# A change to a kernel

A Trainium2 kernel in Tile. Each change is traced through the code before it is run; then its result is given, and at the end why.

## The inputs

From the reference program:

~~~python
D_MODEL = 2048
BATCH = 1
SEQ = 512
DEPTH = 2
N_MIXERS = 2
N_RET_LAYERS = (DEPTH + 1) // 2
N_MLA_LAYERS = DEPTH // 2
EPS = 1e-6
ROPE_BASE = 10000.0
BLOCK = 128
RET_HEADS = 8
RET_DK = D_MODEL // RET_HEADS
RET_DV = 2 * RET_DK
RET_WIDTH = RET_HEADS * RET_DV
RET_QK = RET_HEADS * RET_DK
RET_IN = 2 * RET_QK + 2 * RET_WIDTH
MLA_HEADS = 16
MLA_NOPE = 128
MLA_ROPE = 64
MLA_V = 128
MLA_Q_RANK = 512
MLA_KV_RANK = 512
MLA_WIDTH = MLA_HEADS * MLA_V
MLA_IN = MLA_Q_RANK + MLA_KV_RANK + MLA_ROPE + MLA_WIDTH
kernel_name = "hybrid_retention_mla_adaln"
_drawn_inputs = setup_inputs
def setup_inputs(seed: int = 0) -> dict:
    key = jax.random.key(seed)
    ks = jax.random.split(key, 18)
    def w(k, shape, fan_in, gain=1.0):
        return jax.random.normal(k, shape, jnp.float32) * (gain * fan_in ** -0.5)
    def gain(k, shape):
        return 1.0 + 0.05 * jax.random.normal(k, shape, jnp.float32)
    x = jax.random.normal(ks[0], (BATCH, SEQ, D_MODEL), jnp.float32)
    c = jax.random.normal(ks[1], (BATCH, D_MODEL), jnp.float32)
    start = jax.random.randint(ks[2], (BATCH, 1), 0, 1024, dtype=jnp.int32)
    positions = start + jnp.arange(SEQ, dtype=jnp.int32)[None, :]
    return {
        "x": x,
        "c": c,
        "positions": positions,
        "ada_w": w(ks[3], (DEPTH, D_MODEL, 3 * D_MODEL), D_MODEL, 0.5),
        "ada_b": 0.01 * jax.random.normal(ks[4], (DEPTH, 3 * D_MODEL), jnp.float32),
        "norm_g": gain(ks[5], (DEPTH, D_MODEL)),
        "ret_w_in": w(ks[6], (N_RET_LAYERS, D_MODEL, RET_IN), D_MODEL),
        "ret_gn_g": gain(ks[7], (N_RET_LAYERS, RET_WIDTH)),
        "ret_w_out": w(ks[8], (N_RET_LAYERS, RET_WIDTH, D_MODEL), RET_WIDTH),
        "mla_w_in": w(ks[9], (N_MLA_LAYERS, D_MODEL, MLA_IN), D_MODEL),
        "mla_q_norm_g": gain(ks[10], (N_MLA_LAYERS, MLA_Q_RANK)),
        "mla_w_uq": w(ks[11], (N_MLA_LAYERS, MLA_Q_RANK, MLA_HEADS * (MLA_NOPE + MLA_ROPE)), MLA_Q_RANK),
        "mla_kv_norm_g": gain(ks[12], (N_MLA_LAYERS, MLA_KV_RANK)),
        "mla_w_ukv": w(ks[13], (N_MLA_LAYERS, MLA_KV_RANK, MLA_HEADS * (MLA_NOPE + MLA_V)), MLA_KV_RANK),
        "mla_w_out": w(ks[14], (N_MLA_LAYERS, MLA_WIDTH, D_MODEL), MLA_WIDTH),
        "final_norm_g": gain(ks[15], (D_MODEL,)),
    }
def setup_inputs(seed=0):
    import zlib
    import numpy as np
    out = dict(_drawn_inputs(seed))
    spreads = {}
    factors = {'ada_b': 5.757,
     'norm_g': 2.897,
     'ret_gn_g': 5.685,
     'mla_q_norm_g': 8.0,
     'mla_kv_norm_g': 8.0}
    for name, (base, spread) in spreads.items():
        noise = np.random.default_rng([zlib.crc32(name.encode()), seed]).standard_normal(out[name].shape)
        drawn = base * np.exp(spread * noise) if base else spread * noise
        out[name] = jnp.asarray(drawn.astype(out[name].dtype))
    for name, factor in factors.items():
        out[name] = (out[name] * factor).astype(out[name].dtype)
    return out
~~~

## The kernel

This version passes the check below. Parts that the changes do not touch are left out, as marked.

~~~python
import math
from contextlib import ExitStack, contextmanager
import concourse.bass as bass
import concourse.tile as tile
from concourse import mybir
from concourse.masks import make_causal_mask, make_identity
from concourse._compat import with_exitstack
F32 = mybir.dt.float32
F32R = mybir.dt.float32r
I32 = mybir.dt.int32
AF = mybir.ActivationFunctionType
ALU = mybir.AluOpType
AX = mybir.AxisListType
P = 128
T = 512
NT = T // P
D = 2048
KD = D // P
EPS = 1e-6
RH = 8
MH = 16
# ... lines 22 to 62 left out
):
    nc = tc.nc
    PE, ACT, DVE, POOL = nc.tensor, nc.scalar, nc.vector, nc.gpsimd
    x = x[0]
    w_ret_in, w_ret_out = ret_w_in[0], ret_w_out[0]
    w_mla_in, w_uq, w_ukv, w_mla_out = mla_w_in[0], mla_w_uq[0], mla_w_ukv[0], mla_w_out[0]
    base = ctx.enter_context(tc.tile_pool(name="base", bufs=1))
    psum = ctx.enter_context(tc.tile_pool(name="psum", bufs=4, space=bass.MemoryType.PSUM))
    dram = ctx.enter_context(tc.tile_pool(name="dram", bufs=1, space=bass.MemoryType.DRAM))
# ... lines 72 to 75 left out
    sg2_d = dram.tile([D, T], F32, name="sg2_d")
    o2_d = dram.tile([D, T], F32, name="o2_d")
    c_d = dram.tile([1, D], F32, name="c_d")
    def big(name, dt=F32R):
        return base.tile([P, 2, T], dt, tag="big", bufs=16, name=name)
    def k4(name, dt=F32R):
        return base.tile([P, 2, T], dt, tag="k4", bufs=8, name=name)
    def k4b(name, dt=F32R):
        return base.tile([P, 2, T], dt, tag="k4b", bufs=4, name=name)
    def tmp(name, shape=(P, T)):
        return base.tile(list(shape), F32, tag="tmp", bufs=6, name=name)
    def acc(name):
        return psum.tile([P, T], F32, tag="acc", bufs=4, name=name)
    def aux(name):
        return psum.tile([P, T], F32, tag="aux", bufs=4, name=name)
    def small(name, n=1):
        return base.tile([P, n], F32, tag="small", bufs=24, name=name)
    ident = base.tile([P, P], F32, name="ident")
    make_identity(nc, ident)
    mask = base.tile([P, P], F32, name="mask")
    make_causal_mask(nc, mask, mask_val=-1e30)
# ... lines 97 to 103 left out
        DVE.tensor_scalar(out=v, in0=src, scalar1=mul, scalar2=EPS, op0=ALU.mult, op1=ALU.add)
        r = small(f"{name}_r", n)
        POOL.tensor_tensor(out=r, in0=v, in1=mhalf[:, :n], op=ALU.pow)
        return r
    def split(src, hi, lo):
        ACT.copy(hi, src)
        DVE.tensor_sub(lo, src, hi.bitcast(F32))
    def load_w(parts, a, b, name, later=None, where=None):
        raw = base.tile([P, a, b], F32, tag="raw", bufs=3, name=f"{name}_raw")
        for dst, src in parts:
            nc.sync.dma_start(dst(raw), src)
        where = where or (("whi", 3), ("wlo", 3))
        hi, lo = (
            base.tile([P, a, b], F32R, tag=tag, bufs=n, name=f"{name}_{p}") for p, (tag, n) in zip(("hi", "lo"), where)
        )
# ... lines 119 to 123 left out
    def rows(w, u, n, c0, cn):
        return w[u * n * P : (u + 1) * n * P, c0 : c0 + cn].rearrange("(k p) n -> p k n", p=P)
    def whole(raw):
        return raw
    def mm3(o, lhs, rhs, first, last, seeded=False):
        PE.matmul(o, lhs[0], rhs[0], start=first and not seeded, stop=False, skip_group_check=seeded)
        PE.matmul(o, lhs[0], rhs[1], start=False, stop=False, skip_group_check=seeded)
        return PE.matmul(o, lhs[1], rhs[0], start=False, stop=last, skip_group_check=seeded)
    def chunk(units, banks, lhs, rhs, evac, tail=1, order=None, seeded=False):
        nu, nb = len(units), len(banks)
        order = order or range(nb)
        def emit(w, kts, ki, b, first, last):
            mm3(banks[b], lhs(w, ki, kts[ki], b), rhs(w, ki, kts[ki], b), first, last, seeded)
        for ui, (load, kts) in enumerate(units[: nu - tail]):
            w = load()
            steps = [(ki, b) for ki in range(len(kts)) for b in order]
            if ui == 0:
                steps = [(ki, b) for b in order for ki in range(len(kts))]
            for ki, b in steps:
                emit(w, kts, ki, b, ui == 0 and ki == 0, False)
            yield
        ws = [(load(), kts) for load, kts in units[nu - tail :]]
        for b in range(nb):
            for ti, (w, kts) in enumerate(ws):
                for ki in range(len(kts)):
                    emit(w, kts, ki, b, nu == tail and ti == 0 and ki == 0, ti == tail - 1 and ki == len(kts) - 1)
            evac(b, banks[b])
        yield
    def run(gen, n=None, each=None):
        i = 0
        while n is None or i < n:
            if each is not None:
                each(i)
            if next(gen, StopIteration) is StopIteration:
                return
            i += 1
    def w_block(w, ki, b):
        return w[0][:, ki, b * P : (b + 1) * P], w[1][:, ki, b * P : (b + 1) * P]
    def w_row(w, ki):
        return w[0][:, ki, :], w[1][:, ki, :]
    def act_row(t):
        return t[:, 0, :], t[:, 1, :]
    def act_block(t, b):
        return t[:, 0, b * P : (b + 1) * P], t[:, 1, b * P : (b + 1) * P]
# ... lines 168 to 173 left out
    qn_c, kvn_c = vcol[:, 128:132], vcol[:, 132:136]
# ... lines 175 to 193 left out
        ACT.activation(hf, src, AF.Identity, bias=bi, scale=sc)
# ... lines 195 to 198 left out
        pos_i = base.tile([P, T], I32, tag="tmp", bufs=6, name=f"{name}_pi")
# ... lines 200 to 203 left out
        DVE.tensor_scalar(out=r, in0=r, scalar1=rt[:, col : col + 1], scalar2=None, op0=ALU.mult)
        magic = 1.5 * 2.0**23
        DVE.tensor_scalar(out=k, in0=r, scalar1=1.0 / (2 * math.pi), scalar2=magic, op0=ALU.mult, op1=ALU.add)
        DVE.tensor_scalar(out=k, in0=k, scalar1=-magic, scalar2=None, op0=ALU.add)
        yield
        DVE.tensor_scalar(out=kh, in0=k, scalar1=magic * 2048, scalar2=None, op0=ALU.add)
        DVE.tensor_scalar(out=kh, in0=kh, scalar1=-magic * 2048, scalar2=None, op0=ALU.add)
# ... lines 211 to 213 left out
        for _ in range(4):
# ... lines 215 to 221 left out
        DVE.tensor_scalar(out=r, in0=r, scalar1=lim, scalar2=-lim, op0=ALU.min, op1=ALU.max)
        DVE.scalar_tensor_tensor(out=k, in0=r, scalar=-1.0, in1=r, op0=ALU.mult, op1=ALU.max)
        yield
        ACT.activation(sin, r, AF.Sin)
        ACT.activation(cos, k, AF.Sin, bias=rt[:, 3:4], scale=-1.0)
# ... lines 227 to 229 left out
    def head_units(w, n_units, c0, cn, name, kn=2):
        return [
            (
                lambda u=u: load_w([(whole, rows(w, u, kn, c0, cn))], kn, cn, f"{name}_{u}"),
                [u * kn + i for i in range(kn)],
            )
            for u in range(n_units)
        ]
# ... lines 238 to 256 left out
        cn = 384 if kind == "g" else 512
        tags = (("k4b", 4), ("k4b", 4)) if kind == "g" else (("whi", 3), ("wlo", 3))
        raw = base.tile([P, 2, cn], F32, tag="raw", bufs=3, name=f"{kind}0_{u}_raw")
        c0 = {"v": 4096, "g": 8192}.get(kind)
        for dst, src in qk_parts(0, u) if kind == "qk" else [(whole, rows(w_ret_in, u, 2, c0, cn))]:
# ... lines 262 to 309 left out
        for late in (False, True):
# ... lines 311 to 313 left out
        lhs, rhs = first_sets[kind][1](loaded[kind, kt // 2], kt, b)
        passes = [(0, 0), (0, 1), (1, 0)]
        low = passes.pop(2 if kind == "v" else 1)
# ... lines 317 to 326 left out
    A_, V_, T_, S_ = (getattr(mybir.EngineType, e) for e in ("Activation", "DVE", "PE", "SP"))
    @contextmanager
    def behind(*engines):
        with ExitStack() as stack:
            for e in engines:
                ins = next((i for i in reversed(nc.cur_bb.bb.instructions) if i.engine == e), None)
                if ins is not None:
                    stack.enter_context(tc.issue_after(ins))
            yield
    def queued(fn, *args):
        with behind(A_, V_, T_, S_):
            return fn(*args)
# ... lines 339 to 359 left out
    for j, ps in enumerate(c_ps):
# ... lines 361 to 377 left out
        diags.append(l0p.tile([P, P], F32, tag="diag", bufs=4, name=f"x_diag{t}"))
        DVE.tensor_scalar(out=diags[t], in0=ident, scalar1=norm[t], scalar2=None, op0=ALU.mult)
# ... lines 380 to 392 left out
    def transpose(kt):
        ps = aux(f"xT_ps_{kt}")
        for t in range(NT):
            PE.matmul(
                ps[:, t * P : (t + 1) * P],
                xs[t][kt // 8][:, (kt % 8) // 4, (kt % 4) * P : (kt % 4 + 1) * P],
                diags[t], start=True, stop=True,
            )
        return lambda: ACT.copy(xT[kt // 2][:, kt % 2, :], ps)
    for kt in range(6):
        queued(queued(transpose, kt))
    def load_unit(u):
        here, there = ("qk", "v") if u % 2 == 0 else ("v", "qk")
# ... lines 406 to 411 left out
    late = {}
    def prepare_ahead(u, first=None):
        here, there = ("qk", "v") if u % 2 == 0 else ("v", "qk")
        low = queued(prepares[here, u])
# ... lines 416 to 420 left out
        low = queued(make_first, 2 * u)
        queued(sum_mod, 2 * u + 1, 0)
        queued(low)
        low = queued(prepares["g", u])
        late[u] = queued(prepares[there, u])
# ... lines 426 to 428 left out
        low = queued(make_first, 2 * u + 1)
# ... lines 430 to 435 left out
    low = queued(make_first, 0)
    queued(sum_mod, 1, 0)
    queued(low)
    lows = [queued(prepares[kind, 0]) for kind in ("g", "qk")]
    for low in lows:
# ... lines 441 to 447 left out
    low = queued(make_first, 1)
# ... lines 449 to 454 left out
    low = prepare_behind(1)
# ... lines 456 to 458 left out
        here, there = ("qk", "v") if u % 2 == 0 else ("v", "qk")
# ... lines 460 to 468 left out
        for kt in (2 * u, 2 * u + 1):
            queued(products, here, kt)
        for kt in ahead[:1]:
            queued(queued(transpose, kt))
        for kt in (2 * u, 2 * u + 1):
# ... lines 474 to 488 left out
        for kt in ahead[1:]:
# ... lines 490 to 494 left out
    def keep_rows(ps, dst_d, r0, name, func=AF.Identity, own=None):
# ... lines 496 to 499 left out
    def sums_tile(n, more):
        shape = [P, 2, 2, H]
        if n < 8:
            return base.tile(shape, F32R, tag="k4", bufs=8, name=f"sums_{n}")
        if n < 12:
            return base.tile(shape, F32R, tag="k4b", bufs=4, name=f"sums_{n}")
# ... lines 506 to 508 left out
        for f, kt in ((e, 2 * u), (o, 2 * u + 1)):
# ... lines 510 to 526 left out
    class Step:
        def __init__(self, load=None, prepare=None, multiply=None, follow=None, rows=0, sums=None):
            self.units = [(load, prepare)] if load else []
            self.multiply, self.follow = multiply, follow or (lambda: None)
            self.rows, self.sums = rows, sums
            self.beside = {"load": [], "form": [], "multiply": []}
    def plain_steps(nu, kn, parts, cn, name, take, n, lhs, rhs, evac, seeded=False, **kw):
        banks = {}
        def step(u):
            w = {}
            def load():
                w["raw"] = base.tile([P, kn, cn], F32, tag="raw", bufs=3, name=f"{name}_{u}_r")
                for dst, src in parts(u):
                    nc.sync.dma_start(dst(w["raw"]), src)
            def prepare():
                w["hl"] = [
                    base.tile([P, kn, cn], F32R, tag=tag, bufs=3, name=f"{name}_{u}_{tag[1]}") for tag in ("whi", "wlo")
                ]
                split(w["raw"], *w["hl"])
            def multiply():
# ... lines 547 to 552 left out
                for ki, b in order:
                    last = u == nu - 1 and ki == kn - 1
# ... lines 555 to 577 left out
    def seven_steps(h, block, form, raw_tile, part_tiles, finish, rows):
# ... lines 579 to 589 left out
        def step(second, u):
# ... lines 591 to 626 left out
            def multiply():
# ... lines 628 to 687 left out
    steps = plain_steps(
# ... lines 689 to 692 left out
    for h in range(1, RH):
        if h < 6:
            steps += plain_steps(
# ... lines 696 to 698 left out
                rows=lambda u, h=h: int(h > 1),
# ... lines 700 to 702 left out
    def later_modulation(pieces, silu_c, pool, buffers):
        n = 0
        for i, sect, part in pieces:
            name = f"mod_{i}_{sect}_{part}"
            mc = base.tile([P, 2, 8], F32, tag="mod_c", bufs=2, name=f"{name}_c")
            for b in range(8):
                for j in range(2):
# ... lines 710 to 716 left out
                    def add(aw=aw, j=j, b=b, mc=mc, what=(i, sect, part)):
                        DVE.scalar_tensor_tensor(
                            out=aw, in0=aw, scalar=1.0, in1=silu_c[j], op0=ALU.mult, op1=ALU.mult,
                            accum_out=mc[:, j, b : b + 1],
# ... lines 721 to 724 left out
    def use_modulation(i, sect, part, mc):
        both = small(f"mod_{i}_{sect}_{part}_s", 8)
# ... lines 727 to 755 left out
    def l1_tile(tag, bufs, name, shape=(P, T), dt=F32):
# ... lines 757 to 762 left out
    def rope_half(b1, b2, second, dst, name):
        cos, sin = rotary
        t1, t2 = (tmp(f"{name}_t{i}") for i in range(2))
# ... lines 766 to 769 left out
    def retention(h, own, own2=None):
        raws, sg, qk, v, s_hl, aside, ys, yn = {}, [], [], [], [], {}, [], []
# ... lines 772 to 785 left out
                sg.append(l1_tile("sg", 5, f"sg_{h}_{j}"))
                nc.sync.dma_start(sg[j], g_d[h * T + j * P : h * T + (j + 1) * P, :])
        def rope(n, j):
            dst = (own2 or own)(f"qk_{h}_{n}_{j}p")
            rope_half(raws[f"qk{n}0"], raws[f"qk{n}1"], j == 1, dst, f"rope_{h}_{n}_{j}")
            qk.append(dst)
        def scores():
            aside["s"] = []
            for m in range(NT):
                n = T - m * P
                ps = aux(f"s_{h}_{m}")
                for j in range(2):
                    q, k = qk[j], qk[2 + j]
                    mm3(ps[:, :n], act_block(k, m), (q[:, 0, m * P :], q[:, 1, m * P :]), j == 0, j == 1)
                aside["s"].append(ps)
        def decay_scores():
            for m, ps in enumerate(aside["s"]):
# ... lines 803 to 805 left out
                if m < 3:
                    dst = k4b(f"sT_{h}_{m}")
# ... lines 808 to 817 left out
        def values():
            for i in range(NT):
                ps = aux(f"y_{h}_{i}")
                for m in range(i + 1):
                    o = (i - m) * P
                    mm3(ps, (s_hl[m][0][:, o : o + P], s_hl[m][1][:, o : o + P]), act_row(v[m]), m == 0, m == i)
                ys.append(ps)
# ... lines 825 to 846 left out
        def transposes():
            aside["yT"] = []
            for j in range(4):
                ps = aux(f"yT_{h}_{j}")
                for i in range(NT):
                    PE.transpose(ps[:, i * P : (i + 1) * P], yn[i][:, j * P : (j + 1) * P], ident)
                aside["yT"].append(ps)
        def form_input():
            for j, ps in enumerate(aside["yT"]):
                if j % 2 == 0:
                    hi, lo = (big(f"o1_{p}{h}_{j}") for p in "hl")
# ... lines 858 to 886 left out
    def place(pieces, block, first):
# ... lines 888 to 894 left out
    for h in (6, 7):
        block += plain_steps(
            8, 2, qk_parts_of(h), 512, f"qk{h}", acc, 4,
            lambda w, ki, kt, b: w_block(w, ki, b), lambda w, ki, kt, b: act_row(hT[kt]),
            lambda b, ps, h=h: keep_rows(
                ps, qk_d, (4 * h + b) * P, f"qk{h}_st{b}",
                own=tmp,
# ... lines 902 to 911 left out
        kt = 4 * r + b
# ... lines 913 to 923 left out
        kt = 4 * r + b
        nc.sync.dma_start(o1_res[b, r], x_t[kt * P : (kt + 1) * P, :])
    def x1_out(r, b, half=None):
        kt = 4 * r + b
# ... lines 928 to 943 left out
    def o1_unit(n, r, u, kn, cn, where=(("whi", 3), ("wlo", 3))):
        w = []
        def load():
            w.append(base.tile([P, kn, cn], F32, tag="raw", bufs=3, name=f"o1_{n}_{r}_{u}_r"))
# ... lines 948 to 953 left out
    def o1_product(n, w, kt, ki, b, r, c0=0, cols=slice(0, T), last=False):
        a = [p[:, kt % 2, cols] for p in o1_in[n, kt // 2]]
        o = o1_banks[n, r, b][:, cols]
        first = n == 0 and kt == 0
# ... lines 958 to 962 left out
    def round_steps(n, r, done):
        res = []
        for u in range(NU1):
            w, unit = o1_unit(n, r, u, 2, T)
            step = Step()
            step.units = [unit]
            def multiply(u=u, w=w):
# ... lines 970 to 994 left out
        for r, after in zip(cols, [*cols[1:], None]):
# ... lines 996 to 999 left out
    def outs(r, blocks, half=None):
        late = None
        for b in blocks:
# ... lines 1003 to 1005 left out
            late = add
# ... lines 1007 to 1024 left out
        step.units = [[wide[0]], [wide[1]], [wide[2], wide[4]], [wide[3], wide[5]]][u]
# ... lines 1026 to 1043 left out
    def h2_pair(u, half):
        cols = slice(half * H, (half + 1) * H)
        sides = []
        for kt in (2 * u, 2 * u + 1):
# ... lines 1048 to 1054 left out
            hi, lo = (h2[kt][:, a, cols] for a in range(2))
            ACT.activation(hi, t, AF.Identity, bias=b_col[1][:, kt : kt + 1])
            sides.append((kt, t, hi, lo))
        def lows():
# ... lines 1059 to 1063 left out
    def h2_pairs(*which):
        late = None
        for u, half in which:
            lows = h2_pair(u, half)
            if late is not None:
                late()
            late = lows
# ... lines 1071 to 1082 left out
    def tail2():
# ... lines 1084 to 1092 left out
        lows = queued(h2_pair, 0, 0)
# ... lines 1094 to 1096 left out
    def tail3():
        tail_block(0, 0, 1)
        queued(out_behind, 0, 0, 1)
        lows = queued(h2_pair, 1, 0)
# ... lines 1101 to 1144 left out
    rotary2, kr = [], {}
    def l2_tile(tag, bufs, name, shape=(P, T), dt=F32):
        return pools["l2"].tile(list(shape), dt, tag=tag, bufs=bufs, name=name)
    def g2_steps(gi, **kw):
        def evac(b, ps):
            sgs = l2_tile("sg", 3, f"sgs_{gi}_{b}")
            ACT.activation(sgs, ps, AF.Silu)
            r0 = (gi * 4 + b) * P
            POOL.dma_start(sg2_d[r0 : r0 + P, :], sgs)
# ... lines 1154 to 1158 left out
    def ga_half(u, th):
# ... lines 1160 to 1163 left out
        hi, lo = ga[u].w["hl"]
# ... lines 1165 to 1172 left out
    def kr_load():
        kr["raw"] = base.tile([P, KD, 64], F32, tag="raw", bufs=3, name="kr_raw")
        nc.sync.dma_start(kr["raw"], w_mla_in[:, 1024:1088].rearrange("(k p) n -> p k n", p=P))
    def kr_prepare():
        kr["w"] = [base.tile([P, 8, 2, 64], F32R, tag="k4b", bufs=4, name=f"kr_w{i}") for i in range(2)]
# ... lines 1178 to 1187 left out
    def kr_sum():
        other, kr["sum"] = tmp("kr_other"), l2_tile("o2", 2, "kr_sum")
        for i in range(2):
            ACT.copy(other[64 * i : 64 * i + 64, :], kr["ps"][64 - 64 * i : 128 - 64 * i, :])
        DVE.tensor_add(kr["sum"], kr["ps"], other)
    def rope_quads(ps, t1, name):
        sw = tmp(f"{name}_sw")
        for qd in range(4):
            ACT.copy(sw[32 * qd : 32 * qd + 32, :], ps[32 * (qd ^ 1) : 32 * (qd ^ 1) + 32, :])
        DVE.tensor_mul(t1, ps, rotary2[0])
        DVE.tensor_mul(sw, sw, rotary2[1])
        DVE.tensor_add(t1, t1, sw)
        return t1
    def kr_rope():
        kr["f"] = rope_quads(kr["sum"], l2_tile("o2", 2, "kr_f"), "kr")
# ... lines 1203 to 1210 left out
    front = [Step() for _ in range(3)]
    steps[-1].units = ga[0].units
    front[0].units = ga[1].units
    front[1].units = ga[2].units
    front[0].multiply = front0
    front[1].multiply = lambda: (ga_half(2, 0), ga_half(0, 1), queued(h2_pairs, (3, 0), (3, 1), (4, 0)))
    front[2].multiply = lambda: (ga_half(1, 1), ga_half(2, 1), queued(h2_pairs, (4, 1), (5, 0), (5, 1)))
    steps += front + ga[3:]
    ga[3].beside["form"].append(lambda: h2_pairs((6, 0), (6, 1)))
    ga[4].beside["form"].append(lambda: h2_pairs((7, 0), (7, 1)))
    ga[6].units.append((kr_load, kr_prepare))
    ga[6].beside["multiply"].append(kr_products)
    ga[7].beside["form"].append(kr_sum)
    g1 = g2_steps(1)
    g1[0].beside["form"].append(kr_rope)
    steps += g1
    def staged2(name):
        f = [l2_tile("pp", 5, f"{name}{i}", (P, 2, H)) for i in range(2)]
        return f
    def more2(shape, name):
        return l2_tile("pt", 4, name, shape, F32R)
    for u, step in enumerate((ga[5], ga[7], g1[0], g1[2], g1[3], g1[5], g1[6], g1[7])):
        step.beside["form"].append(lambda u=u: form_sums(u, h2, sums2, staged2, more2))
    latent = {}
    def latent_rows(x_, s_, y_, m4, m5):
        for n, tag, bufs in (("q", "pp", 5), ("kv", "sg", 3)):
            latent[n] = [l2_tile(*(("pp", 5) if n == "q" or t == 3 else ("sg", 3)), f"{n}_{t}") for t in range(NT)]
        for n, ps in (("q", x_), ("kv", s_)):
            for b in range(2):
                ACT.copy(latent[n][b], ps[b])
# ... lines 1241 to 1247 stand in the diff
        latent[n, "r"] = rsqrt(ss, NT, 1.0 / 512, f"{n}_r")
    def latent_scale(n):
        for t in range(NT):
            r, v = latent[n, "r"][:, t : t + 1], latent[n][t]
            if t % 2:
                ACT.activation(v, v, AF.Identity, scale=r)
            else:
                DVE.tensor_scalar(out=v, in0=v, scalar1=r, scalar2=None, op0=ALU.mult)
    def latent_transposes(n):
        latent[n, "ps"] = []
        for j in range(4):
            ps = aux(f"{n}T_{j}")
            for t in range(NT):
                PE.transpose(ps[:, t * P : (t + 1) * P], latent[n][t][:, j * P : (j + 1) * P], ident)
            latent[n, "ps"].append(ps)
    def latent_parts(n, g_c):
        latent[n, "T"] = []
        for j, ps in enumerate(latent[n, "ps"]):
            dst = k4(f"{n}T_{j}")
            ACT.activation(dst[:, 0, :], ps, AF.Identity, scale=g_c[:, j : j + 1])
            DVE.scalar_tensor_tensor(
                out=dst[:, 1, :], in0=ps, scalar=g_c[:, j : j + 1], in1=dst[:, 0, :].bitcast(F32),
                op0=ALU.mult, op1=ALU.subtract,
            )
            latent[n, "T"].append(dst)
    wc = w_mla_in[:, 0:1024].rearrange("k (j n) -> k j n", j=2)
    turns2 = turns(
        ((lambda: pools["l2"], "bw", 2), (lambda: base, "raw", 3)),
        ((lambda: pools["l2"], ("bm", "bm"), 2), *3 * ((lambda: base, ("whi", "wlo"), 3),)),
    )
    steps += seven_steps(
        "c", lambda kt, j: wc[kt * P : (kt + 1) * P, j, :], lambda n, u, b: form(h2, sums2, n, u, b), *turns2,
# ... lines 1280 to 1291 stand in the diff
        while "l1" not in pools:
            yield None
        l1p = pools["l1"]
        yield from later_modulation([(1, 1, n) for n in range(2)], load_c(l1p, "odd1", 2), l1p, [("odd0", 2)])
        while "l2" not in pools:
            yield None
        yield from later_modulation(
            [(1, 2, n) for n in range(2)], load_c(base, "k4b", 4), pools["l2"], [("bw", 2), ("pt", 4), ("pt", 4)]
        )
    later = all_rows()
    loads = [load for step in steps for load, _ in step.units]
    fetched = []
    def prepare_for(i):
        units = steps[i].units if i < len(steps) else ()
        with behind(V_, A_):
            for _, prepare in units:
                prepare()
        return len(units)
    with behind(S_):
        for load in loads[:3]:
            load()
    n_loaded = 3
    n_prepared = prepare_for(0)
    for b in range(4):
        queued(keep_rows, qk0[b], qk_d, b * P, f"qk0_st{b}", AF.Identity, in_turn(b))
    for b in range(3):
        queued(keep_rows, g0[b], g_d, b * P, f"g0_st{b}", AF.Silu, tmp)
    for i, step in enumerate(steps):
# ... lines 1320 to 1327 left out
        with behind(S_):
            while n_loaded < min(n_prepared + 3, len(loads)):
                loads[n_loaded]()
                n_loaded += 1
            if i in (n_p, n_l2):
                pool, tables, n0 = (pools["l1"], rotary, 0) if i == n_p else (pools["l2"], rotary2, 2)
                for n, name in enumerate(("cos", "sin")):
# ... lines 1335 to 1338 left out
        n_prepared += prepare_for(i + 1)
        with behind(V_, A_):
            for form_ in step.beside["form"]:
                form_()
        with behind(T_):
            step.multiply()
        with behind(T_):
            for multiply in step.beside["multiply"]:
                multiply()
        with behind(V_, A_):
            for add in fetched:
                add()
            fetched = []
            if step.sums is not None:
                form_sums(step.sums, hT, sums1, staged1, more1)
        if i + 1 < len(steps):
            for _ in range(steps[i + 1].rows):
                with behind(S_):
                    fetched += [f for f in (next(later, None),) if f is not None]
        with behind(V_, A_, T_):
            step.follow()
    for adds in (fetched, later):
# ... lines 1361 to 1497 stand in the diff
            nc.sync.dma_start(o2_in[u], o2_d[u * 2 * P : (u + 1) * 2 * P, :].rearrange("(k p) n -> p k n", p=P))
        hi, lo = k4b(f"o2_h{r}_{u}"), k4b(f"o2_l{r}_{u}")
        split(o2_in[u], hi, lo)
        return hi, lo
    o2_split = {}
    def o2_unit(r, u, kn, cn, where=None):
        wt = load_w([(whole, rows(w_mla_out, u, kn, r * T, cn))], kn, cn, f"o2_w{r}_{u}", where=where)
        k = r, u * kn // 2
        if k not in o2_split:
            o2_split[k] = o2_parts(*k)
        return wt, o2_split[k]
    def o2_moving(w, kt, cols=slice(0, T)):
        return tuple(a[:, kt % 2, cols] for a in w[1])
    def o2_out(kt, ps, half=None):
        cols = slice(0, T) if half is None else slice(half * H, (half + 1) * H)
        if kt not in o2_res:
            tag, bufs = ("sg", 3) if kt >= 13 else ("pp", 5)
            o2_res[kt] = l2p.tile([P, T], F32, tag=tag, bufs=bufs, name=f"o2_xr{kt}")
            nc.sync.dma_start(o2_res[kt], x1_d[kt * P : (kt + 1) * P, :])
        v = x2[kt // 2][:, kt % 2, cols]
        DVE.scalar_tensor_tensor(
            out=v, in0=ps[:, cols], scalar=gate_c[1][:, kt : kt + 1], in1=o2_res[kt][:, cols],
            op0=ALU.mult, op1=ALU.add,
# ... lines 1521 to 1523 left out
        else:
            sq = tmp(f"x2_sq{kt}_{half}")[:, cols]
            ACT.activation(sq, v, AF.Square)
            DVE.tensor_add(ss2[:, cols], ss2[:, cols], sq)
        ACT.activation(v, v, AF.Identity, scale=final_c[:, kt : kt + 1])
    for r in range(2):
        run(
            chunk(
                [(lambda u=u: o2_unit(r, u, 2, T), [2 * u, 2 * u + 1]) for u in range(KD // 2)],
                [(acc, aux)[r](f"o2_{r}_{b}") for b in range(4)],
                lambda w, ki, kt, b: w_block(w[0], ki, b), lambda w, ki, kt, b: o2_moving(w, kt),
# ... lines 1535 to 1538 left out
    banks2 = [(acc, aux)[b // 4](f"o2_2_{b}") for b in range(8)]
    ends = []
    def o2_product(u, w, b, cols=slice(0, T)):
        for i, j in ((0, 0), (0, 1), (1, 0)):
            PE.matmul(
# ... lines 1544 to 1612 left out
~~~

## The check

Each version is built for the chip and then run in the instruction-level simulator with its race detector on. The run must end, and the outputs must be finite and agree with the reference within bounds. A version can fail by a data race, a semaphore race, a deadlock, NaN or inf, wrong values, a read of memory that it has not written, or a refusal by the build. The simulator fills memory that was never written with NaN and refuses most reads of bytes that still belong to an earlier tile. Tile gives a tile its slot at its first write; tiles of one tag take their slots in the order in which the code first writes them, while other ready work may be reordered; a deadlock over slots is found when the kernel is built.

## Change 1, to the kernel above

~~~diff
--- before.py
+++ after.py
@@ -1241,7 +1241,10 @@
         for b in range(2):
             DVE.tensor_add(latent["q"][2 + b], m4[b], y_[b])
             DVE.tensor_add(latent["kv"][2 + b], m5[b], y_[b])
+    qn_s = base.tile([P, NT], F32, name="qn_s")
     def latent_norm(n):
+        if n == "q":
+            DVE.tensor_scalar(out=qn_s, in0=qn_c, scalar1=192.0**-0.5, scalar2=None, op0=ALU.mult)
         ss = small(f"ss_{n}", NT)
         for t in range(NT):
             ACT.activation(tmp(f"{n}_sq{t}"), latent[n][t], AF.Square, accum_out=ss[:, t : t + 1])
@@ -1280,12 +1283,238 @@
         latent_rows, lambda second, u: 0,
     )
     g23 = g2_steps(2, rows=lambda u: 2) + g2_steps(3, rows=lambda u: 2)
-    for i, n, g_c in ((0, "q", qn_c), (1, "kv", kvn_c)):
+    for i, n, g_c in ((0, "q", qn_s), (1, "kv", kvn_c)):
         g23[i].beside["form"].append(lambda n=n: latent_norm(n))
         g23[i + 1].beside["form"].append(lambda n=n: latent_scale(n))
         g23[2 + 2 * i].beside["multiply"].append(lambda n=n: latent_transposes(n))
         g23[3 + 2 * i].beside["form"].append(lambda n=n, g_c=g_c: latent_parts(n, g_c))
     steps += g23
+    NPR = MH // 2
+    heads2, krope = {}, []
+    def parted(src, hi, lo):
+        ACT.copy(hi, src)
+        return lambda: DVE.tensor_sub(lo, src, hi.bitcast(F32))
+    def rope_swap(ps, name):
+        sw = tmp(f"{name}_sw")
+        for qd in range(4):
+            ACT.copy(sw[32 * qd : 32 * qd + 32, :], ps[32 * (qd ^ 1) : 32 * (qd ^ 1) + 32, :])
+        return sw
+    def rope_own(ps, name):
+        t1 = tmp(f"{name}_t1")
+        DVE.tensor_mul(t1, ps, rotary2[0])
+        return t1
+    def rope_turn(t1, sw):
+        DVE.tensor_mul(sw, sw, rotary2[1])
+        DVE.tensor_add(t1, t1, sw)
+    def rope_highs(t1, dst):
+        for s in range(2):
+            own = slice(64 * s, 64 * s + 64)
+            ACT.copy(dst[own, s, :], t1[own, :])
+    def rope_lows(t1, dst):
+        for s in range(2):
+            own, other = (slice(64 * (s ^ j), 64 * (s ^ j) + 64) for j in range(2))
+            DVE.tensor_sub(dst[other, s, :], t1[own, :], dst[own, s, :].bitcast(F32))
+    unit_raw, unit_parts = {}, {}
+    def unit_load(kind, pr, u):
+        cn = 384 if kind == "uq" else 512
+        raw = unit_raw[kind, pr, u] = base.tile([P, 2, cn], F32, tag="raw", bufs=3, name=f"{kind}_{pr}_{u}_r")
+        w = w_uq if kind == "uq" else w_ukv
+        nc.sync.dma_start(raw, rows(w, u, 2, pr * cn, cn))
+    def unit_prepare(kind, pr, u):
+        raw = unit_raw.pop((kind, pr, u))
+        cn, tags = (384, (("whi", 3), ("wlo", 3))) if kind == "uq" else (512, 2 * (("k4b", 4),))
+        hi, lo = unit_parts[kind, pr, u] = [
+            base.tile([P, 2, cn], F32R, tag=t, bufs=n, name=f"{kind}_{pr}_{u}_{i}") for i, (t, n) in enumerate(tags)
+        ]
+        if kind == "ukv":
+            return parted(raw, hi, lo)
+        r4 = raw.rearrange("p k (s n) -> p k s n", s=2)
+        lows = [
+            parted(
+                r4[:, :, :, i0 : i0 + n],
+                *(a[:, :, o0 : o0 + 2 * n].rearrange("p k (s n) -> p k s n", s=2) for a in (hi, lo)),
+            )
+            for o0, n, i0 in ((256, 64, 128), (0, 128, 0))
+        ]
+        return lambda: [low() for low in lows]
+    def unit(kind, pr, u):
+        return lambda: unit_load(kind, pr, u), lambda: unit_prepare(kind, pr, u)()
+    unit_order = [("ukv", 0, 1)] + [(kind, pr, u) for pr in range(1, NPR) for kind in ("uq", "ukv") for u in range(2)]
+    unit_state = [0, 0]
+    def units_ahead():
+        with behind(S_):
+            while unit_state[0] < min(unit_state[1] + 3, len(unit_order)):
+                unit_load(*unit_order[unit_state[0]])
+                unit_state[0] += 1
+    def next_unit(kind):
+        if unit_state[1] == len(unit_order) or unit_order[unit_state[1]][0] != kind:
+            return lambda: None
+        low = queued(unit_prepare, *unit_order[unit_state[1]])
+        unit_state[1] += 1
+        def late():
+            queued(low)
+            units_ahead()
+        return late
+    def uq_products(pr, b):
+        ps = heads2[pr]["uq", b] = acc(f"uq_{pr}_{b}")
+        for kt in range(4):
+            mm3(ps, w_block(unit_parts["uq", pr, kt // 2], kt % 2, b), act_row(latent["q", "T"][kt]), kt == 0, kt == 3)
+    def uk_products(pr, b):
+        ps = heads2[pr]["uk", b] = acc(f"uk_{pr}_{b}")
+        for kt in range(4):
+            w = tuple(a[:, kt % 2, b * 256 : b * 256 + P] for a in unit_parts["ukv", pr, kt // 2])
+            mm3(ps, w, act_row(latent["kv", "T"][kt]), kt == 0, kt == 3)
+    def uv_products(pr, j):
+        ps = heads2[pr]["uv", j] = acc(f"uv_{pr}_{j}")
+        for t in (2 * j, 2 * j + 1):
+            for kt in range(4):
+                w = tuple(
+                    a[:, kt % 2].rearrange("p (s n) -> p s n", s=2)[:, :, 128:256] for a in unit_parts["ukv", pr, kt // 2]
+                )
+                o = ps[:, (t % 2) * 256 : (t % 2 + 1) * 256]
+                mm3(o, act_block(latent["kv", "T"][kt], t), w, kt == 0, kt == 3)
+    def part_pair(pr, key, b):
+        dst = heads2[pr][key, b, "T"] = big(f"{key}T_{pr}_{b}")
+        return parted(heads2[pr][key, b], dst[:, 0, :], dst[:, 1, :])
+    def part_values(pr, j):
+        v = base.tile([P, 2, 2, 256], F32R, tag="big", bufs=16, name=f"v2_{pr}_{j}")
+        heads2[pr]["v", j] = v
+        return parted(heads2[pr]["uv", j].rearrange("p (t n) -> p t n", t=2), v[:, :, 0, :], v[:, :, 1, :])
+    def attend(h):
+        pr, s = h // 2, h % 2
+        own = heads2[pr]
+        ps, p_, nb, pt, side = [], [], [], [], {}
+        def scores(i):
+            n = (i + 1) * P
+            ps.append(aux(f"a_{h}_{i}"))
+            qn, kn, qr = own["uq", s, "T"], own["uk", s, "T"], own["qr"]
+            mm3(ps[i][:, :n], act_block(qn, i), (kn[:, 0, :n], kn[:, 1, :n]), True, False)
+            for a in range(2):
+                PE.matmul(ps[i][:, :n], qr[:, s, i * P : n], krope[0][:, a, :n], start=False, stop=a == 1)
+        def exps(i):
+            n = (i + 1) * P
+            if i == 0:
+                side["sm"] = small(f"sm_{h}", NT)
+                if s == 0:
+                    p_.extend(l2_tile("pp", 5, f"p_{h}_{j}") for j in range(NT))
+                else:
+                    both = [l2_tile("bm", 2, f"p_{h}_{j}", (P, 2, T)) for j in range(2)]
+                    p_.extend(both[j // 2][:, j % 2, :] for j in range(NT))
+            DVE.tensor_add(ps[i][:, i * P : n], ps[i][:, i * P : n], mask)
+            nb.append(small(f"nb_{h}_{i}"))
+            DVE.tensor_reduce(out=nb[i], in_=ps[i][:, :n], axis=AX.X, op=ALU.max, negate=True)
+            ACT.activation(p_[i][:, :n], ps[i][:, :n], AF.Exp, bias=nb[i], accum_out=side["sm"][:, i : i + 1])
+        def reciprocals():
+            side["rs"] = small(f"rs_{h}", NT)
+            DVE.reciprocal(side["rs"], side["sm"])
+        def normalise():
+            for i in range(NT):
+                v, r = p_[i][:, : (i + 1) * P], side["rs"][:, i : i + 1]
+                if s == 0:
+                    ACT.activation(v, v, AF.Identity, scale=r)
+                else:
+                    DVE.tensor_scalar(out=v, in0=v, scalar1=r, scalar2=None, op0=ALU.mult)
+        place = [(0, 0), (1, 0), (2, 0), (1, 384)]
+        def transposes():
+            side["pT"] = [aux(f"pT_{h}_{j}") for j in range(3)]
+            for j, ms in ((0, (0,)), (1, (1, 3)), (2, (2,))):
+                for m in ms:
+                    for i in range(m, NT):
+                        o = place[m][1] + (i - m) * P
+                        PE.transpose(side["pT"][j][:, o : o + P], p_[i][:, m * P : (m + 1) * P], ident)
+        def split_pt(j):
+            w = 256 if j == 2 else 512
+            pt.append(l2_tile("pt", 4, f"pt_{h}_{j}", (P, 2, T), F32R))
+            return parted(side["pT"][j][:, :w], pt[j][:, 0, :w], pt[j][:, 1, :w])
+        def load_gate():
+            side["sg"] = l2_tile("sg", 3, f"sg2_{h}")
+            nc.sync.dma_start(side["sg"], sg2_d[h * P : (h + 1) * P, :])
+        def values():
+            po = side["o"] = aux(f"o_{h}")
+            for m in range(NT):
+                j, o = place[m]
+                w = T - m * P
+                mm3(
+                    po[:, m * P :], tuple(own["v", m // 2][:, m % 2, a, s * P : (s + 1) * P] for a in range(2)),
+                    (pt[j][:, 0, o : o + w], pt[j][:, 1, o : o + w]), m == 0, m == NT - 1,
+                )
+        def result():
+            o2 = l2_tile("o2", 2, f"o2_{h}")
+            DVE.tensor_mul(o2, side["o"], side["sg"])
+            POOL.dma_start(o2_d[h * P : (h + 1) * P, :], o2)
+        return scores, exps, lambda: (queued(reciprocals), queued(normalise)), transposes, split_pt, load_gate, values, result
+    def attention_step(pr):
+        nx = pr + 1
+        here = [attend(2 * pr + s) for s in range(2)] if pr >= 0 else ()
+        both = heads2[nx] = {}
+        units_ahead()
+        if here:
+            (sc0, ex0, no0, tr0, sp0, lg0, va0, re0), (sc1, ex1, no1, tr1, sp1, lg1, va1, re1) = here
+            queued(lg0)
+            queued(lg1)
+        low = next_unit("ukv")
+        if here:
+            for i in range(NT):
+                queued(sc0, i)
+            for i in range(NT):
+                queued(ex0, i)
+        low()
+        if here:
+            no0()
+        queued(uq_products, nx, 2)
+        if here:
+            for i in range(NT):
+                queued(sc1, i)
+            for i in range(NT):
+                queued(ex1, i)
+        t1 = queued(rope_own, both["uq", 2], f"qr_{nx}")
+        low = next_unit("ukv") if here else lambda: None
+        if here:
+            no1()
+        low()
+        for b in range(2):
+            queued(uq_products, nx, b)
+        sw = queued(rope_swap, both["uq", 2], f"qr_{nx}")
+        low = queued(part_pair, nx, "uq", 0)
+        queued(rope_turn, t1, sw)
+        queued(low)
+        low = queued(part_pair, nx, "uq", 1)
+        if here:
+            queued(tr0)
+        queued(low)
+        lows = [queued(sp0, j) for j in range(3)] if here else []
+        both["qr"] = big(f"qr_{nx}")
+        queued(rope_highs, t1, both["qr"])
+        for low in lows:
+            queued(low)
+        queued(rope_lows, t1, both["qr"])
+        for b in range(2):
+            queued(uk_products, nx, b)
+            low = queued(part_pair, nx, "uk", b)
+            low_w = next_unit("uq")
+            queued(low)
+            low_w()
+        if here:
+            queued(va0)
+            queued(re0)
+            queued(tr1)
+            for low in [queued(sp1, j) for j in range(3)]:
+                queued(low)
+        for j in range(2):
+            queued(uv_products, nx, j)
+            queued(queued(part_values, nx, j))
+        if here:
+            queued(va1)
+            queued(re1)
+    def krope_parts():
+        krope.append(big("kr"))
+        split(kr["f"], krope[0][:, 0, :], krope[0][:, 1, :])
+    first = Step(multiply=lambda: (queued(krope_parts), attention_step(-1)))
+    first.units = [unit("ukv", 0, 0)]
+    steps[-1].units += [unit("uq", 0, u) for u in range(2)]
+    steps.append(first)
+    for pr in range(NPR - 1):
+        steps.append(Step(multiply=lambda pr=pr: attention_step(pr)))
     def all_rows():
         pieces = [(i, s_, n) for i, s_ in ((0, 2), (1, 0)) for n in range(2)]
         yield from later_modulation(pieces, load_c(lpp, "bm", 2), lpp, [("bw", 2)])
@@ -1361,137 +1590,31 @@
         for add in adds:
             add()
     l2p = pools["l2"]
-    cqT, ckvT = latent["q", "T"], latent["kv", "T"]
-    krope = big("kr")
-    split(kr["f"], krope[:, 0, :], krope[:, 1, :])
-    def rope_queries(ps, dst, name):
-        t1 = rope_quads(ps, tmp(f"{name}_t1"), name)
-        for s in range(2):
-            own, other = (slice(64 * (s ^ j), 64 * (s ^ j) + 64) for j in range(2))
-            ACT.copy(dst[own, s, :], t1[own, :])
-            DVE.tensor_sub(dst[other, s, :], t1[own, :], dst[own, s, :].bitcast(F32))
-    scale = 192.0**-0.5
-    def attention(h, qn, qr, kn, v, s):
-        pn = []
+    last = [attend(2 * NPR - 2 + s) for s in range(2)]
+    def scored(pieces):
+        scores, exps, normalise = pieces[:3]
+        pieces[5]()
         for i in range(NT):
-            n = (i + 1) * P
-            ps = aux(f"a_{h}_{i}")
-            mm3(ps[:, :n], act_block(qn, i), (kn[:, 0, :n], kn[:, 1, :n]), True, False)
-            for a in range(2):
-                PE.matmul(ps[:, :n], qr[:, s, i * P : n], krope[:, a, :n], start=False, stop=a == 1)
-            DVE.tensor_add(ps[:, i * P : n], ps[:, i * P : n], mask)
-            mx = small(f"mx_{h}_{i}")
-            DVE.tensor_reduce(out=mx, in_=ps[:, :n], axis=AX.X, op=ALU.max)
-            nb = small(f"nb_{h}_{i}")
-            DVE.tensor_scalar(out=nb, in0=mx, scalar1=-scale, scalar2=None, op0=ALU.mult)
-            p_ = l2p.tile([P, T], F32, tag="pp", bufs=5, name=f"p_{h}_{i}")
-            sm = small(f"sm_{h}_{i}")
-            ACT.activation(p_[:, :n], ps[:, :n], AF.Exp, bias=nb, scale=scale, accum_out=sm)
-            rs = small(f"rs_{h}_{i}")
-            DVE.reciprocal(rs, sm)
-            DVE.tensor_scalar(out=p_[:, :n], in0=p_[:, :n], scalar1=rs, scalar2=None, op0=ALU.mult)
-            pn.append(p_)
-        yield
-        ptb = [aux(f"pT_{h}_{j}") for j in range(3)]
-        place = [(0, 0), (1, 0), (2, 0), (1, 384)]
-        pt = [l2p.tile([P, 2, T], F32R, tag="pt", bufs=4, name=f"pt_{h}_{j}") for j in range(3)]
-        for j, ms in ((0, (0,)), (1, (1, 3)), (2, (2,))):
-            for m in ms:
-                for i in range(m, NT):
-                    o = place[m][1] + (i - m) * P
-                    PE.transpose(ptb[j][:, o : o + P], pn[i][:, m * P : (m + 1) * P], ident)
-            w = 256 if j == 2 else 512
-            split(ptb[j][:, :w], pt[j][:, 0, :w], pt[j][:, 1, :w])
-        yield
-        po = aux(f"o_{h}")
-        for m in range(NT):
-            j, o = place[m]
-            w = T - m * P
-            mm3(
-                po[:, m * P :],
-                tuple(v[m // 2][:, m % 2, a, s * P : (s + 1) * P] for a in range(2)),
-                (pt[j][:, 0, o : o + w], pt[j][:, 1, o : o + w]),
-                m == 0, m == NT - 1,
-            )
-        sg = l2p.tile([P, T], F32, tag="sg", bufs=3, name=f"sg2_{h}")
-        nc.sync.dma_start(sg, sg2_d[h * P : (h + 1) * P, :])
-        o2 = l2p.tile([P, T], F32, tag="o2", bufs=2, name=f"o2_{h}")
-        DVE.tensor_mul(o2, po, sg)
-        POOL.dma_start(o2_d[h * P : (h + 1) * P, :], o2)
-        yield
-    def pair_tiles(pr):
-        qn = [big(f"qn_{pr}_{s}") for s in range(2)]
-        qr = big(f"qr_{pr}")
-        kn = [big(f"kn_{pr}_{s}") for s in range(2)]
-        v = [base.tile([P, 2, 2, 256], F32R, tag="big", bufs=16, name=f"v2_{pr}_{j}") for j in range(2)]
-        return qn, qr, kn, v
-    def uq_chunk(pr, qn, qr):
-        def unit(u):
-            raw = base.tile([P, 2, 384], F32, tag="raw", bufs=3, name=f"uq_raw{pr}_{u}")
-            nc.sync.dma_start(raw, rows(w_uq, u, 2, pr * 384, 384))
-            hi = base.tile([P, 2, 384], F32R, tag="whi", bufs=3, name=f"uq_hi{pr}_{u}")
-            lo = base.tile([P, 2, 384], F32R, tag="wlo", bufs=3, name=f"uq_lo{pr}_{u}")
-            r4 = raw.rearrange("p k (s n) -> p k s n", s=2)
-            for o0, n, i0 in ((0, 128, 0), (256, 64, 128)):
-                split(
-                    r4[:, :, :, i0 : i0 + n],
-                    *(a[:, :, o0 : o0 + 2 * n].rearrange("p k (s n) -> p k s n", s=2) for a in (hi, lo)),
-                )
-            return hi, lo
-        def evac(b, ps):
-            if b < 2:
-                split(ps, qn[b][:, 0, :], qn[b][:, 1, :])
-            else:
-                rope_queries(ps, qr, f"qr_{pr}")
-        return chunk(
-            [(lambda u=u: unit(u), [2 * u, 2 * u + 1]) for u in range(2)], [acc(f"uq_{pr}_{b}") for b in range(3)],
-            lambda w, ki, kt, b: w_block(w, ki, b), lambda w, ki, kt, b: act_row(cqT[kt]), evac,
-        )
-    def ukv_chunk(pr, kn, v):
-        kb = [acc(f"uk_{pr}_{b}") for b in range(2)]
-        vb = [acc(f"uv_{pr}_{b}") for b in range(2)]
-        outs = kb + [vb[t // 2][:, (t % 2) * 256 : (t % 2 + 1) * 256] for t in range(NT)]
-        def lhs(w, ki, kt, b):
-            if b < 2:
-                return tuple(a[:, ki, b * 256 : b * 256 + P] for a in w)
-            return act_block(ckvT[kt], b - 2)
-        def rhs(w, ki, kt, b):
-            if b < 2:
-                return act_row(ckvT[kt])
-            return tuple(a[:, ki].rearrange("p (s n) -> p s n", s=2)[:, :, 128:256] for a in w)
-        def evac(b, ps):
-            if b < 2:
-                split(ps, kn[b][:, 0, :], kn[b][:, 1, :])
-            elif b % 2 == 1:
-                j = (b - 2) // 2
-                split(vb[j].rearrange("p (t n) -> p t n", t=2), v[j][:, :, 0, :], v[j][:, :, 1, :])
-        return chunk(head_units(w_ukv, 2, pr * 512, 512, f"ukv_{pr}"), outs, lhs, rhs, evac, tail=2)
-    pairs = []
-    tiles_ = pair_tiles(0)
-    run(uq_chunk(0, *tiles_[:2]))
-    run(ukv_chunk(0, *tiles_[2:]))
-    for pr in range(MH // 2):
-        qn, qr, kn, v = tiles_
-        a0, a1 = (attention(2 * pr + s, qn[s], qr, kn[s], v, s) for s in range(2))
-        next(a0)
-        if pr + 1 < MH // 2:
-            tiles_ = pair_tiles(pr + 1)
-            uq = uq_chunk(pr + 1, *tiles_[:2])
-            run(uq, 1)
-            next(a1)
-            next(a0)
-            run(uq)
-            next(a0)
-            next(a1)
-            run(ukv_chunk(pr + 1, *tiles_[2:]))
-            next(a1)
-    l2_hooks = {0: (a1,), 1: (a0,), 2: (a0, a1), 3: (a1,)}
+            scores(i)
+            exps(i)
+        normalise()
+    def transposed(pieces):
+        pieces[3]()
+        for j in range(3):
+            pieces[4](j)()
+    def valued(pieces):
+        pieces[6]()
+        pieces[7]()
+    scored(last[0])
+    l2_hooks = {
+        0: lambda: scored(last[1]), 1: lambda: transposed(last[0]),
+        2: lambda: (valued(last[0]), transposed(last[1])), 3: lambda: valued(last[1]),
+    }
     x2 = [k4(f"x2_{j}", F32) for j in range(KD // 2)]
     ss2 = l2p.tile([P, T], F32, tag="o2", bufs=2, name="x2_ss")
     o2_in, o2_res = {}, {}
     def o2_hooks(i):
-        for gen in l2_hooks.get(i, ()):
-            next(gen, None)
+        l2_hooks.get(i, lambda: None)()
     def o2_parts(r, u):
         if u not in o2_in:
             o2_in[u] = big(f"o2_in{u}", F32)
~~~

### Trace

1. Hunks in order.
 - Hunk 1: new base tile `qn_s` [128,4], written in `latent_norm("q")`.
 - Hunk 2: `qn_s` replaces `qn_c` for q. Attention is rebuilt as closures and appended to `steps`: `first`, then seven pair steps. Tags touched: raw(3), whi/wlo(3), k4b(4), big(16), tmp(6), small(24), l2 pp(5), bm(2), pt(4), sg(3), o2(2). PSUM: acc(4), aux(4).
 - Hunk 3: the old generators go; heads 14 and 15 run through `l2_hooks`.

2. Scale. `qn_s` = `qn_c`·192^-0.5 is written in g23[0]'s form and read by `latent_parts` in g23[3], for all four columns. Both products in `scores` use q built from it: `qn` against `kn`, and `qr` against the unscaled `krope`. So the scale enters once. `exps` drops `scale=`, and `tensor_reduce(... negate=True)` gives the bias −max. The mask is −1e30 unscaled, and exp of it is 0. The values agree.

3. Main loads. `steps[-1].units += [unit("uq", 0, u) ...]` runs before `steps.append(first)`, so the last g23 step (call it L) has units g15, uq00, uq01, and `first` has ukv00. At iteration L−1 the loop loads up to `n_prepared + 3`, exactly these three raws, and then prepares them. At L, ukv00 is loaded and prepared. Every raw slot is freed by a prepare emitted earlier.

4. Is there a cycle in whi/wlo at L−1? Live tiles are g14 (its products come later in the code), g15, uq00, and then uq01, a fourth on three slots. The `ACT.copy` for uq01 waits for g14's products. Those PE products need g14's parts, prepared an iteration earlier, h2, and banks the chunk already holds. They sit `behind(T_)`, after earlier PE work only, and the L−1 forms added here feed nothing to them. ACT waits on PE, and PE does not wait on that ACT copy, so no cycle forms.

5. k4b: `load_c(base, "k4b", 4)` holds silu_c during the (1,2) modulation. The `silu_c[j]` index with two j values means two tiles. ukv00 takes the other two slots at L. ukv01, in `attention_step(-1)`, needs the silu_c slots. Would `later` still be running, to be drained only after all steps? The (1,2) rows number 2 pieces × 8 b × 2 j = 32; g23 asks for 2 × 16 = 32. The last two are fetched at L−1, and their adds are emitted at L, after the multiply and before `first`. Sections (1,0) and (1,1) feed h2, which is formed before these steps, so no earlier rows should remain. The exact yields are left out, so this closes on the printed counts only.

6. `unit_order` by hand: ukv01, uq10, uq11, ukv10, ukv11, uq20, ...
 - Step −1: one `next_unit("ukv")` takes ukv01; the second is skipped because `here` is empty. The two "uq" calls take uq10 and uq11.
 - Step 0 takes ukv10, ukv11, uq20, uq21.
 - Step 6 takes ukv70 and ukv71; both "uq" calls then find the end and return empty lambdas.
 Each kind matches its request. `late` emits the low half before `units_ahead`, so a raw's readers precede the load that reuses it. ukv10 overwrites ukv0 only after step −1's `uv_products`. uq10 and uq11 follow all `uq_products(0, ·)`.

7. Does `uq_products(nx, 2)` read unwritten weights? For nx=0, main prepared both uq00 and uq01, low halves included. For nx≥1 the prior step ran both `low_w()`. `uk_products` follows both ukv lows in its own step. The column pieces (256,64,128) and (0,128,0) cover 256..383 and 0..255, the whole 384. Closed.

8. big: `kr` plus seven per pair (uq 2, qr 1, uk 2, v 2). Two pairs and kr make 15 of 16; pair pr−1 is finished by `va1` of the prior step. At `first`, the h2 tiles are released by g23's last products. In the tail, kr + 7 + eight `o2_in` = 16. It fits.

9. PSUM acc per step: uq2, uq0, uq1, uk0, uk1, uv0, uv1. The fifth, uk1, needs uq2, whose readers `rope_own` and `rope_swap` are both emitted before. uv0 needs uq0, already parted. aux: four scores, released by four exps, then the next head's four; three pT, released by the lows of `sp0`; then `o`, then three pT of the other head after `va0`/`re0`. Every reuse follows its release in code, so queue order closes no ring.

10. In `uv_products`, two groups share a bank: t even in columns 0..255, t odd in 256..511. The PSUM page of the Trainium skill states that `first_mm` clears bits, not data, over the whole bank. The even group has finished all four kt when the odd one starts, and the columns are disjoint, so no partial sum is lost.

11. l2 slots.
 - pp: four for an even head; latent q and kv_3 are done at g23's transposes.
 - bm: the odd head's two [128,2,512] tiles, after the c steps have used them.
 - pt: three per head on four slots; `sp1` is emitted after `va0`.
 - sg: two gate tiles, freed by `re0`/`re1`.
 - o2: kr_f is freed by `krope_parts`, ahead of the first `result`.
 The p tiles are written on columns 0..(i+1)·128−1, and `transposes` reads only m ≤ i. pT reads are 512, 512 and 256 columns: m=1 fills 384, m=3 fills 128 at 384, m=2 fills 256. All are written.

12. The rope split: t1 lives from `rope_own` to `rope_lows`, while sw is one more tmp. `rope_highs` writes the own half and `rope_lows` the other, so all 128 partitions of `qr` are written before the next step's scores. The inputs of `tensor_sub` both start at `own`, one quadrant, so the two-quadrant hazard on the VectorE page does not arise.

13. Names and tail: attend's tuple of eight unpacks in the order sc, ex, no, tr, sp, lg, va, re; `pieces[3..7]` match. `attend` reads `heads2[pr]` after the previous step created it, and `krope[0]` is appended before any scores. Hooks score head 15 at 0, transpose 14 at 1, value 14 and transpose 15 at 2, value 15 at 3, as the old generators did. `x2` in k4 comes after all latent products, which end in the seventh pair step.

14. No fault was followed to a failure. The riskiest new access is ukv01's write into the k4b slots held by silu_c; the 32 rows against `rows=lambda u: 2` on sixteen steps close it. Next is uq01's fourth whi tile, closed by step 4. Residual doubt lies in the left-out loop lines and in that exact row count. The forecast is a pass.

Verdict before the run: it passes the check (chance of passing: 81 in 100).

### Result

The version passed the check. It also gave the right result on a Trainium2 chip.

## Why change 1 passed

A near version deadlocked:

~~~text
DeadlockException: Deadlock detected!
Tile ukv_0_1_0_14321 (needed by I-14323, InstTensorCopy from kernel.py::109) is waiting for a slot of tag 'k4b' of pool 'base' (bufs=4); all of that tag's slots are held by c_k4b0_13613, c_k4b1_13614, ukv_0_0_0_14317, ukv_0_0_1_14318.
Tile uq_0_2_14375 (needed by I-14376, InstMatmult from kernel.py::129) is waiting for a slot of tag 'acc' of pool 'psum' (bufs=4); all of that tag's slots are held by g2_3_0_14051, g2_3_1_14052, g2_3_2_14053, g2_3_3_14054.
[cut]
~~~

From that version to this one (the hunks that bear on the fault; 9 others are left out):

~~~diff
--- before.py
+++ after.py
@@ -1324,15 +1328,17 @@
         ]
         if kind == "ukv":
-            split(raw, hi, lo)
-            return
+            return parted(raw, hi, lo)
         r4 = raw.rearrange("p k (s n) -> p k s n", s=2)
-        for o0, n, i0 in ((256, 64, 128), (0, 128, 0)):
-            split(
+        lows = [
+            parted(
                 r4[:, :, :, i0 : i0 + n],
                 *(a[:, :, o0 : o0 + 2 * n].rearrange("p k (s n) -> p k s n", s=2) for a in (hi, lo)),
             )
+            for o0, n, i0 in ((256, 64, 128), (0, 128, 0))
+        ]
+        return lambda: [low() for low in lows]
     def unit(kind, pr, u):
-        return lambda: unit_load(kind, pr, u), lambda: unit_prepare(kind, pr, u)
-    unit_order = [(kind, pr, u) for pr in range(1, NPR) for kind in ("uq", "ukv") for u in range(2)]
+        return lambda: unit_load(kind, pr, u), lambda: unit_prepare(kind, pr, u)()
+    unit_order = [("ukv", 0, 1)] + [(kind, pr, u) for pr in range(1, NPR) for kind in ("uq", "ukv") for u in range(2)]
     unit_state = [0, 0]
     def units_ahead():
@@ -1442,10 +1453,13 @@
             queued(lg0)
             queued(lg1)
+        low = next_unit("ukv")
+        if here:
             for i in range(NT):
                 queued(sc0, i)
             for i in range(NT):
                 queued(ex0, i)
-            next_unit("ukv")
-            queued(no0)
+        low()
+        if here:
+            no0()
         queued(uq_products, nx, 2)
         if here:
@@ -1493,5 +1511,5 @@
         split(kr["f"], krope[0][:, 0, :], krope[0][:, 1, :])
     first = Step(multiply=lambda: (queued(krope_parts), attention_step(-1)))
-    first.units = [unit("ukv", 0, u) for u in range(2)]
+    first.units = [unit("ukv", 0, 0)]
     steps[-1].units += [unit("uq", 0, u) for u in range(2)]
     steps.append(first)
~~~

The weakest place is the tag `k4b` with four slots. `load_c(base, "k4b", 4)` keeps two silu_c tiles there for the (1,2) modulation, and each `ukv` unit takes two more.

In the last g23 step, `prepare_for(i + 1)` comes before `for add in fetched`, and the last adds still read silu_c. So only one `ukv` unit fits in that prepare. Three lines keep it so: `first.units = [unit("ukv", 0, 0)]`, `unit_order = [("ukv", 0, 1)] + ...`, and `low = next_unit("ukv")` moved outside `if here:`. The second unit is then prepared in `attention_step(-1)`, after the adds.

The near version had `for u in range(2)` in `first.units`. Its message names the pair of holders: `ukv_0_1_0_14321` waits while c_k4b0_13613, c_k4b1_13614 and the two ukv_0_0 tiles hold all four slots.

The ring is likely this: the copy waits for silu_c's last adds. These are issued `behind(V_, A_)`, after the `DVE.tensor_sub` of the same unit, and that subtraction needs the copy. `uq_0_2_14375` waiting for the g2_3 banks is likely a follower.

The rule that a slot goes at the first write is stated under the check. Tile frees it only after the tile's last access, and the message shows all four slots still held. A build deadlock gives no program.

The trace in hindsight. The forecast was right. Step 5 decided it: it put the silu_c tiles in two `k4b` slots, ukv00 in the other two, and the last adds after the multiply but before `first`. It did not spell out the ring through the DVE order, but its reason is the real one.

Recounted: 2 × 8 × 2 = 32 rows against 2 × 16 = 32, seven `big` tiles per pair, 15 of 16 for two pairs and `kr`, seven `acc` tiles per step on four banks.

Step 5 rested on left-out yields and on g23 having 16 steps; step 4 rested on left-out product lines. The near message confirms two silu_c holders, and the pass settles both doubts for the build. The chip run also gave the right result.

To carry over. When weight units are prepared ahead in a tag shared with tiles whose last readers are issued later in the same step, count the slots at the prepare and check whether those readers are queued behind it.
